# A change to a kernel

A Trainium2 kernel in raw Bass. Each change is traced through the code before it is run; then its result is given, and at the end why.

## The inputs

From the reference program:

~~~python
D_MODEL = 1024
BATCH = 1
SEQ = 256
DEPTH = 2
CHUNK = 64
EPS = 1e-6
GMLP_BLOCK = 128
A_HEADS = 4
A_WIDTH = D_MODEL // 2
A_HEAD_DIM = A_WIDTH // A_HEADS
POOL_WINDOWS = (2, 4, 8, 16)
B_GROUPS = len(POOL_WINDOWS)
B_WIDTH = D_MODEL // 2
B_GROUP_DIM = B_WIDTH // B_GROUPS
AB_IN_WIDTH = 2 * A_WIDTH + B_WIDTH
AB_OUT_WIDTH = A_WIDTH + B_WIDTH
RWKV_HEAD_DIM = 64
RWKV_HEADS = D_MODEL // RWKV_HEAD_DIM
DECAY_RANK = max(32, round(1.8 * D_MODEL ** 0.5 / 32) * 32)
AAA_RANK = max(32, round(1.8 * D_MODEL ** 0.5 / 32) * 32)
MV_RANK = max(32, round(1.3 * D_MODEL ** 0.5 / 32) * 32)
GATE_RANK = max(32, round(0.6 * D_MODEL ** 0.8 / 32) * 32)
GN_EPS = 64e-5
FFN_HIDDEN = ((8 * D_MODEL // 3 + 255) // 256) * 256
N_EVEN = (DEPTH + 1) // 2
N_ODD = DEPTH // 2
DEPTH_2 = 1
CONV_DIM = 1024
CONV_KERNEL = 31
N_HEADS = 8
QK_NOPE_DIM = 128
QK_ROPE_DIM = 64
V_HEAD_DIM = 128
Q_LORA_RANK = 384
KV_LORA_RANK = 256
ROPE_THETA = 10000.0
Q_BLOCK = 128
N_BRANCHES = 2
def setup_inputs(seed=0):
    out = dict(first_inputs(seed))
    for name, value in second_inputs(seed + 1).items():
        if name != "x":
            out[name + "_2"] = value
    return out
def setup_inputs(seed=0):
    import zlib
    import numpy as np
    out = dict(_drawn_inputs(seed))
    spreads = {}
    factors = {'ffn_norm': 2.889,
     'final_norm': 2.98,
     'sgu_gain': 6.13,
     'rwkv_w1': 8.0,
     'rwkv_w2': 8.0,
     'rwkv_a0': 3.2,
     'rwkv_a1': 3.386,
     'rwkv_a2': 3.439,
     'rwkv_k_k': 3.658,
     'rwkv_ln_w': 3.125,
     'rwkv_ln_b': 6.662,
     'b_ada_2': 3.875,
     'g_pre_mix_2': 7.677,
     'g_post_mix_2': 28.172,
     'g_pre_mlp_2': 24.687,
     'g_post_mlp_2': 30.048,
     'conv_b_2': 64.0,
     'conv_norm_g_2': 44.976,
     'conv_norm_b_2': 200.0,
     'q_norm_g_2': 8.0,
     'kv_norm_g_2': 8.0}
    for name, (base, spread) in spreads.items():
        noise = np.random.default_rng([zlib.crc32(name.encode()), seed]).standard_normal(out[name].shape)
        drawn = base * np.exp(spread * noise) if base else spread * noise
        out[name] = __import__('jax').numpy.asarray(drawn.astype(out[name].dtype))
    for name, factor in factors.items():
        out[name] = (out[name] * factor).astype(out[name].dtype)
    return out
~~~

## The kernel

This version passes the check below. Parts that the changes do not touch are left out, as marked.

~~~python
from contextlib import ExitStack
import numpy as np
import concourse.bass as bass
from concourse import mybir
F32 = mybir.dt.float32
F32R = mybir.dt.float32r
I32 = mybir.dt.int32
ACT = mybir.ActivationFunctionType
ALU = mybir.AluOpType
AX_X = mybir.AxisListType.X
P = 128
D = 1024
SEQ = 256
NT = SEQ // P
KT = D // P
EPS = 1e-6
GN_EPS = 64e-5
FFN = 2816
FC = 256
NFFN = FFN // FC
# ... lines 21 to 25 left out
HD = 64
CH = 64
# ... lines 28 to 30 left out
NOPE, ROPE, VD = 128, 64, 128
QL, KL = 384, 256
CK = 31
SLOT = 2048
# ... lines 35 to 87 left out
SHARED = {
    "ff_act": (("ffn0.act", 22), ("ffn1.act", 22), ("mlp.act", 16)),
    "ff_mT": (("ffn0.mT", 11), ("ffn1.mT", 11), ("mlp.mT", 16)),
    "ff_h": (("ffn0.h", 11), ("ffn1.h", 11), ("mlp.h", 16)),
    "ff_gh": (("ffn0.gh", 11), ("ffn1.gh", 11), ("mlp.gh", 16)),
    "ff_gl": (("ffn0.gl", 11), ("ffn1.gl", 11), ("mlp.gl", 16)),
    "dma_1": (("conv_rows", 16), ("wkv.a0", 128), ("fin_vec", 16)),
    "dma_2": (("more_masks", 16), ("wkv.a1", 128), ("post_vec", 32)),
# ... lines 96 to 109 stand in the diff
    "pe_10": (("rank_T", 4), ("at.s", 8)),
    "pe_11": (("logit", 8), ("at.T", 8)),
    "pe_12": (("cum", 1), ("conv_mm", 8)),
    "pe_18": (("ffn0.out", 3), ("ffn1.out", 3), ("ukv.k", 1), ("out.t", 4), ("mlp.out", 3)),
# ... lines 114 to 201 left out
def B(name):
    return BASE.get(name, 0)
IN_ORDER = (1, 2, 0)
OUT_ORDER = ((1, 1), (0, 1), (0, 0), (1, 0))
O_ORDER = ((0, 0), (1, 0), (0, 1), (1, 1))
class Plan:
    def __init__(self):
        self.uses, self.loads, self.next = [0, 0, 0], [0, 0, 0], 2
        self.order, self.at = [], {}
        self.spared = [0, 0, 0]
    def block(self, name, width=SLOT, dmas=1, slot=None, spare=False):
# ... lines 213 to 215 left out
        self.at[name] = (s, self.uses[s], self.loads[s], width)
# ... lines 217 to 220 left out
        self.at[name] = (list(self.uses), list(self.loads))
# ... lines 222 to 265 left out
def build(nc, A, masks_d, pool_d, out):
    plan = make_plan()
    ctx = ExitStack()
    with ctx:
        def sb(name, shape, dt=F32):
            return ctx.enter_context(nc.sbuf_tensor(name, shape, dt))
        sems = {}
        def S(name):
            name = HOME.get(name, name)
            if name not in sems:
                sems[name] = ctx.enter_context(nc.semaphore(name.replace(".", "_")))
            return sems[name]
# ... lines 278 to 285 left out
        xl, xl_plain = rounded("xl", [P, KT, SEQ])
        gh, gh_plain = rounded("gh", [P, 2, SEQ])
        gl, gl_plain = rounded("gl", [P, 2, SEQ])
        wide = sb("wide", [P, 11 * 2048])
# ... lines 290 to 296 left out
        side = sb("side", [P, D])
# ... lines 298 to 300 left out
        ones = sb("ones", [P, P])
# ... lines 302 to 307 left out
        ps = ctx.enter_context(nc.psum_tensor("ps", [P, 8, 512], F32))
        def W(i, off=0, n=2048):
            return wide[:, i * 2048 + off:i * 2048 + off + n]
        def W3(i, a, off=0, n=2048):
            return W(i, off, n).rearrange("p (a b) -> p a b", a=a)
        ident = masks[:, 0:P]
# ... lines 314 to 337 left out
        ccol, unused, first = sm(8), sm(1), sm(1)
        modc = sm(48)
        left, left_eps = sm(4), sm(4)
        sc1, sc2 = sm(8), sm(8)
# ... lines 342 to 400 left out
        block = ctx.enter_context(nc.Block())
        @block.sync
        def _(sp):
# ... lines 404 to 489 left out
            def load_ffn(l):
                uses, _ = plan.at[f"ffn{l}"]
                gate, up, down = A["ffn_w_gate"][l], A["ffn_w_up"][l], A["ffn_w_down"][l]
                def load_gu(c):
                    n0 = c * FC if isinstance(c, int) else sp.snap(c * FC)
# ... lines 495 to 519 left out
            def load_mlp():
                uses, _ = plan.at["mlp"]
                up, down = A["w_mlp_in_2"][0], A["w_mlp_out_2"][0]
                def load_up(s, c, use):
                    n0 = c * FC if isinstance(c, int) else sp.snap(c * FC)
# ... lines 525 to 551 left out
            sp.dma_start(W(6, 256, D)[0:CK, :], A["conv_w_2"][0]).then_inc(S("conv_rows"), 16)
            sp.dma_start(W3(4, 4, 0, 512), A["sgu_w_s"][0].rearrange("h i j -> i h j")).then_inc(S("sgu_w"), 16)
            sp.dma_start(W(4, 1536, 512), A["sgu_gain"][0].partition_broadcast(P)).then_inc(S("sgu_gain"), 16)
            load_block(plan.order[4])
            sp.dma_start(W3(4, 4, 1024, 512), A["pool_w"][0].rearrange("g c d -> c g d")).then_inc(S("mixw"), 16)
# ... lines 557 to 559 left out
            sp.dma_start(ccol, A["c_2"][0].rearrange("(p k) -> p k", k=KT)).then_inc(S("c_loaded"), 16)
            sp.dma_start(posi[:, :], A["positions_2"][0].rearrange("(t p) -> p t", p=P), allow_slow_non_contiguous=True).then_inc(S("pos"), 16)
            for name in plan.order[6:]:
                if name in ("ffn0", "ffn1"):
                    load_ffn(int(name[3]))
                elif name == "mlp":
# ... lines 566 to 568 left out
            for t in range(NT):
                for c in range(2):
                    sp.wait_ge(S("post2.add"), B("post2.add") + 2 * t + c + 1)
# ... lines 572 to 580 stand in the diff
            pool.wait_ge(S("ones"), B("ones") + 1)
            nc.gpsimd.memset(lowr[64:65, 0:2 * SEQ], 1.0).then_inc(S("lowr_one"), 1)
# ... lines 583 to 586 left out
            pool.wait_ge(S("near_unit"), B("near_unit") + 1)
            pool.wait_ge(S("wst"), B("wst") + 1)
# ... lines 589 to 600 stand in the diff
                return ap.rearrange("p (h c) -> p h c", c=HD)
            tmps = WKV_TMP(W, raw, xh_plain)
            def near_rows(g):
                blocks = tmps[g]["xt"].rearrange("p (y u b c) -> p y u b c", y=2, u=4, b=4)
                pairs = tmps[g]["xt"].rearrange("p (u n) -> p u n", u=8)
                rows = NEAR_ROWS(W, g // 2).rearrange("p (y g u c) -> p y g u c", y=2, g=2, u=4)[:, :, g % 2]
# ... lines 607 to 609 left out
                nc.gpsimd.tensor_tensor(rows, blocks[:, :, :, 0, :], blocks[:, :, :, 1, :], ALU.add).then_inc(S("near_rows"), 1)
            for hh in range(2):
                o, n0 = slice(512 * hh, 512 * hh + 512), B("fold") + 4 * hh
                for t in range(NT):
                    b0 = t * RH + 8 * hh
                    nc.gpsimd.tensor_tensor(by_head(BTERM(W, side, gh_plain, gl_plain, hh, t)), by_head(vv[:, t, o]),
                                            bon[:, b0:b0 + 8].unsqueeze(2).to_broadcast([P, 8, HD]), ALU.mult).then_inc(S("fold"), 1)
                pool.wait_ge(S("ln_vec"), B("ln_vec") + 32)
                for t in range(NT):
                    bt = BTERM(W, side, gh_plain, gl_plain, hh, t)
                    pool.wait_ge(S("fold"), n0 + 1 + t)
# ... lines 621 to 626 left out
            for hh in range(2):
                o, n0 = slice(512 * hh, 512 * hh + 512), B("fold") + 8 + 4 * hh
# ... lines 629 to 631 left out
                for t in range(NT):
                    bt = BTERM(W, side, gh_plain, gl_plain, hh, t)
                    pool.wait_ge(S("fold"), n0)
                    nc.gpsimd.tensor_tensor(bt, bt, GATE(xl_plain, hh, t), ALU.mult).then_inc(S("fold"), 1)
                for t in range(NT):
                    gate = GATE(xl_plain, hh, t)
                    pool.wait_ge(S("fold"), n0 + 1 + t)
                    nc.gpsimd.tensor_tensor(gate, gate, LN(wh_plain)[:, o], ALU.mult).then_inc(S("fold"), 1)
# ... lines 640 to 652 stand in the diff
                pe.matmul(o, lh, rh, start=start, stop=False)
# ... lines 654 to 657 left out
            def spin(bank, n):
                for _ in range(n):
                    pe.matmul(ps[:, bank, 0:P], ident, ident, start=True, stop=True)
            def arrive(name):
                s, use, _, _ = plan.at[name]
# ... lines 663 to 676 left out
            def linear(what, xname, n_chunks, xcount=0, n=512, free=None, after=None, by_tile=False, c0=0):
                for c in range(c0, n_chunks):
                    if free:
                        free(c)
                    o = [ps[:, 2 * t + c if by_tile else 2 * (c % 2) + t, 0:n] for t in range(NT)]
                    for k in range(2):
                        s = arrive((what, c, k))
                        if c == 0:
                            pe.wait_ge(S(xname), B(xname) + xcount + 4 * (k + 1))
                        half(s, range(4 * k, 4 * k + 4), o, n, k == 0, k == 1).then_inc(w_used[s], 1)
                        if after and (c, k) in after:
                            after[c, k]()
# ... lines 689 to 730 left out
            def ffn_loop(l, added):
                f = f"ffn{l}"
                uses, _ = plan.at[f]
                def gu_half(k, c, b):
                    pe.wait_ge(lo_ready[k], uses[k] + c + 1)
                    pe.wait_ge(lo_ready[k], uses[k] + 1)
                    m = half(k, range(4 * k, 4 * k + 4), [ps[:, b, :], ps[:, b + 1, :]], 512, k == 0, k == 1)
                    m.then_inc(w_used[k], 1)
                def body(i, first, before_last=False):
                    if not first:
                        pe.wait_ge(S(f + ".h"), B(f + ".h") + i + 1)
                    gu_half(0, i + 1, 4)
                    pe.wait_ge(S(f + ".h"), B(f + ".h") + i + 1)
                    pe.wait_ge(S(f + ".h"), B(f + ".h") + 1)
                    hidden_transposes(f)
                    gu_half(1, i + 1, 4)
                    pe.wait_ge(S(f + ".gl"), B(f + ".gl") + i + 1)
                    pe.wait_ge(lo_ready[2], uses[2] + i + 1)
                    pe.wait_ge(lo_ready[2], uses[2] + 1)
                    down_part(2, 0, first)
                    if before_last:
                        pe.wait_ge(S(f + ".h"), B(f + ".h") + i + 2)
                        hidden_transposes(f)
                    down_part(2, 1, first).then_inc(w_used[2], 1)
                pe.wait_ge(S(f + ".xl"), B(f + ".xl") + 4)
                pe.wait_ge(lo_ready[0], uses[0] + 1)
                m = half(0, range(0, 2), [ps[:, 0, :], ps[:, 1, :]], 512, True, False)
                pe.wait_ge(S(added), B(added) + 4)
                raw_transposes(f, (2, 3))
                m = half(0, range(2, 4), [ps[:, 0, :], ps[:, 1, :]], 512, False, False, 2)
                m.then_inc(w_used[0], 1)
                pe.wait_ge(S(f + ".xl"), B(f + ".xl") + 8)
                gu_half(1, 0, 0)
                body(0, True)
                with pe.Fori(1, NFFN - 2) as i:
                    body(i, False)
                body(NFFN - 2, False, True)
                pe.wait_ge(S(f + ".gl"), B(f + ".gl") + NFFN)
                pe.wait_ge(lo_ready[0], uses[0] + NFFN + 1)
                last_down(f)
# ... lines 771 to 806 left out
                def body(c, s_next, use_next):
                    pe.wait_ge(S("mlp.act"), B("mlp.act") + c)
                    pe.wait_ge(S("mlp.act"), B("mlp.act") + 1)
                    up_turned(s_next, use_next)
                    down(c)
# ... lines 812 to 1179 left out
            def next_state(hh, c):
# ... lines 1181 to 1184 left out
                for j in range(4):
                    for e in range(2):
                        rows, o = slice(64 * e, 64 * e + 64), slice(256 * hh + j * HD, 256 * hh + (j + 1) * HD)
                        m = pe.matmul(ps[rows, b, j * HD:(j + 1) * HD], f[rows, o], src[rows, o], start=True, stop=True)
                m.then_inc(S("state_F"), 1)
            def from_states(hh, t):
                pe.wait_ge(S("wkv.done"), B("wkv.done") + 2 * hh + t + 1)
                pe.wait_ge(S("state"), B("state") + 2 * hh + t + 1)
                for j in range(4):
                    for p in range(1 - t, 2):
                        src = WKV_S(W, side, 2 * t + p)
                        for e in range(2):
                            rows, o = slice(64 * e, 64 * e + 64), slice(256 * hh + j * HD, 256 * hh + (j + 1) * HD)
# ... lines 1198 to 1268 left out
            pe.wait_ge(S("mix1.add"), B("mix1.add") + 2)
# ... lines 1270 to 1296 stand in the diff
                arrive(("glu", 0, 1))
# ... lines 1298 to 1304 left out
            def glu_free(c):
                if c >= 2:
# ... lines 1307 to 1314 stand in the diff
                            m = turn(ps[:, 4 + c, j * SEQ + t * P:j * SEQ + (t + 1) * P],
# ... lines 1316 to 1322 stand in the diff
                for k in range(2):
                    s = arrive(("lat", n, k))
                    half(s, range(4 * k, 4 * k + 4), o, nw, k == 0, k == 1).then_inc(w_used[s], 1)
                    if (n, k) == (0, 0):
                        turn_u(3)()
            lat = W(3, 0, 2 * 704).rearrange("p (t n) -> p t n", t=NT)
            def turn_latents():
                pe.wait_ge(S("lat_n"), B("lat_n") + 4)
                pe.wait_ge(S("u_put"), B("u_put") + 4)
# ... lines 1332 to 1403 left out
            def scores(j):
                if j:
                    pe.wait_ge(S("at.sc"), B("at.sc") + 4 * j)
                for t in range(NT):
# ... lines 1408 to 1411 left out
                    for e in range(2):
                        rows = slice(64 * e, 64 * e + 64)
# ... lines 1414 to 1520 left out
        def _(act):
            n_chain = [0]
            def link(ins):
                ins.then_inc(S("act_chain"), 1)
                n_chain[0] += 1
                act.wait_ge(S("act_chain"), B("act_chain") + n_chain[0])
# ... lines 1527 to 1533 left out
            def split(*names):
                for name in names:
                    s, use, loaded, width = plan.at[name]
                    split_hi(s, use, loaded, width)
# ... lines 1538 to 1589 left out
            def ffn_loop(f, uses, loads, per, fn, before_gh=None, after_gh=None, after_first=None):
                def gu(k, c):
                    split_hi(k, uses[k] + c, loads[k] + per[k] * c + per[k])
                def body(i, last):
                    if last:
                        split_hi(0, uses[0] + NFFN, loads[0] + per[0] * NFFN + per[2])
                    else:
                        gu(0, i + 1)
                    act.wait_ge(w_used[1], uses[1] + i + 1)
                    if not isinstance(i, int):
                        act.wait_ge(S(f + ".h"), B(f + ".h") + i)
                        act.wait_ge(S(f + ".h"), B(f + ".h") + 1)
                    elif i > 0:
                        act.wait_ge(S(f + ".h"), B(f + ".h") + i)
                    for t in range(NT):
                        act.activation(silu[:, t, :], ps[:, FFN_BANK(i) + t, 0:FC], fn, scale=nrs[f][:, t:t + 1]).then_inc(S(f + ".act"), 1)
                    if not last:
                        gu(1, i + 1)
                    elif before_gh:
                        before_gh()
                    act.wait_ge(S(f + ".mT"), B(f + ".mT") + i + 1)
                    if not last:
                        act.wait_ge(w_used[2], uses[2] + i)
                    act.wait_ge(S(f + ".mT"), B(f + ".mT") + 1)
                    act.activation((xh if last else gh)[:, 0:2, :], ps[:, 6, :].rearrange("p (a n) -> p a n", a=2), ACT.Copy).then_inc(S(f + ".gh"), 1)
                    if not last:
                        split_hi(2, uses[2] + i, loads[2] + per[2] * i + per[2])
                    elif after_gh:
                        after_gh()
                for n in range(3):
                    body(n, False)
                    if after_first:
                        after_first(n)
                with act.Fori(3, NFFN - 1) as i:
                    body(i, False)
                body(NFFN - 1, True)
            def mlp_loop():
                uses, loads = plan.at["mlp"]
                free = [n - m for n, m in zip(uses, plan.spared)]
# ... lines 1629 to 1646 left out
                def body(c, s, use):
                    last = isinstance(c, int) and c == NMLP - 1
                    act.wait_ge(w_used[s], free[s] + use + 1)
                    act.wait_ge(w_used[s], free[s] + 1)
                    act.wait_ge(S("mlp.h"), B("mlp.h") + c)
                    act.wait_ge(S("mlp.h"), B("mlp.h") + 1)
                    act.activation(silu[:, :, :], ps[:, 4 + s, :].rearrange("p (a n) -> p a n", a=2), ACT.Relu).then_inc(S("mlp.act"), 1)
                    if last:
                        split_hi(0, uses[0] + NMLP // 2, loads[0] + 16 * (NMLP // 2) + 16)
                    elif not isinstance(c, int):
                        up(s, use + 1)
                    act.wait_ge(S("mlp.h"), B("mlp.h") + c + 1)
                    act.wait_ge(S("mlp.h"), B("mlp.h") + 1)
                    if not last:
                        act.wait_ge(w_used[2], free[2] + c)
                    act.activation((xh if last else gh)[:, 0:2, :], hmid[:, :, :], ACT.Copy).then_inc(S("mlp.gh"), 1)
                    if not last:
                        split_hi(2, uses[2] + c, loads[2] + 16 * c + 16, spared=plan.spared[2])
# ... lines 1665 to 1677 left out
            s0, _, loaded, _ = plan.at["ab_in", 1, 0]
# ... lines 1679 to 1687 left out
            s1, _, loaded, _ = plan.at["ab_in", 1, 1]
# ... lines 1689 to 1699 left out
            for t in range(NT):
                act.activation(za[:, t, AW:D], ps[:, t, :], ACT.Gelu, scale=nrs["mix0"][:, t:t + 1]).then_inc(S("v_ready"), 1)
# ... lines 1702 to 1706 left out
            for t in range(NT):
                act.activation(zb[:, t, :], ps[:, 2 + t, :], ACT.Copy, scale=nrs["mix0"][:, t:t + 1]).then_inc(S("zb_ready"), 1)
            split(("ab_in", 0, 1), ("ab_out", 1, 1), ("ab_out", 0, 1))
            used(act, ("ab_in", 0, 0))
            for b in range(2):
                act.wait_ge(S("yb_T"), B("yb_T") + b + 1)
                for j in range(2):
                    kt = 2 * b + j
                    act.activation(xh[:, kt, :], ps[:, 6 + b, j * SEQ:(j + 1) * SEQ], ACT.Identity,
                                   scale=col("pool_scale", kt)).then_inc(S("ab.yh"), 1)
            used(act, ("ab_in", 0, 1))
            for t in range(NT):
                act.activation(za[:, t, 0:AW], ps[:, t, :], ACT.Gelu, scale=nrs["mix0"][:, t:t + 1]).then_inc(S("u_ready"), 1)
            split(("ab_out", 0, 0))
            for b in range(2):
                act.wait_ge(S("ya_T"), B("ya_T") + b + 1)
# ... lines 1723 to 1725 left out
            u_, l_ = plan.at["ffn0"]
            split_hi(0, u_[0], l_[0] + 32)
            split_hi(1, u_[1], l_[1] + 32)
            norm_hi("ffn0", "ffn_norm", 0, kps=(0, 1))
# ... lines 1730 to 1737 stand in the diff
                if n == 2:
                    return
                w, i, a, b = ((rank_wa, 1, 0, RANK), (rank_wa, 4, RANK, 2 * RANK))[n]
                for kt in range(KT):
                    m = act.activation(w[1][:, kt, a:b], w[0][:, kt, a:b], ACT.Copy, scale=col("rwkv_mu", i * KT + kt))
# ... lines 1743 to 1747 left out
            ffn_loop("ffn0", u_, l_, (32, 32, 16), ACT.Silu, lambda: split(("k", 0, 0)), first_k_block, ranks_by_mix)
            for t in range(NT):
                act.wait_ge(S("ffn0.add"), B("ffn0.add") + 2 * (t + 1))
# ... lines 1751 to 1756 stand in the diff
                    kt = 4 * k + j
                    act.activation(hT_of["mix1"][:, kt, t * P:(t + 1) * P], turned("mix1", t, k)[:, j, :], ACT.Identity,
                                   scale=col("mix_norm", KT + kt)).then_inc(S("mix1.hA"), 1)
# ... lines 1760 to 1818 left out
            def decay_exps(n):
                buf = DECAY_BUF[n % 2]
# ... lines 1821 to 1828 left out
            for n in range(2 * NT):
                buf = DECAY_BUF[n % 2]
# ... lines 1831 to 1841 left out
            def bank(g, i):
# ... lines 1843 to 1940 left out
            for t in range(NT):
# ... lines 1942 to 1954 stand in the diff
            norm_std("ffn1", "mix1.add", 4)
            act.wait_ge(S("ffn1.rs"), B("ffn1.rs") + 1)
            def late_vectors(n):
                if n == 0:
                    act.dma_start(W(8, 0, D), A["final_norm"].partition_broadcast(P)).then_inc(S("fin_vec"), 16)
                    act.dma_start(W(6, 0, D), A["g_post_mix_2"][0].partition_broadcast(P)).then_inc(S("post_vec"), 16)
                    act.dma_start(W(6, D, D), A["g_post_mlp_2"][0].partition_broadcast(P)).then_inc(S("post_vec"), 16)
            def second_glu_block():
                sqrt_table()
                s, use, loaded, _ = plan.at["glu", 0, 1]
                act.wait_ge(raw_loaded[s], loaded)
                act.wait_ge(w_used[s], use)
                act.activation(wh[:, s, 0:1024], raw[:, s, 0:1024], ACT.Copy).then_inc(S("glu.half"), 1)
                act.activation(wh[:, s, 1024:SLOT], raw[:, s, 1024:SLOT], ACT.Copy).then_inc(hi_ready[s], 1)
            ffn_loop("ffn1", u_, l_, (32, 32, 16), ACT.Silu, lambda: split(("glu", 0, 0)), second_glu_block, late_vectors)
            for t in range(NT):
                act.wait_ge(S("ffn1.add"), B("ffn1.add") + 2 * (t + 1))
# ... lines 1972 to 1980 left out
            act.wait_ge(S("modc"), B("modc") + 1)
# ... lines 1982 to 1998 left out
            def u_put(c):
# ... lines 2000 to 2041 left out
            gates = wide[:, 6 * 2048:8 * 2048].rearrange("p (t n) -> p t n", t=NT)
# ... lines 2043 to 2163 left out
            u_, l_ = plan.at["mlp"]
# ... lines 2165 to 2210 left out
        def _(v):
            n_chain = [0]
            def link(ins):
                ins.then_inc(S("dve_chain"), 1)
                n_chain[0] += 1
                v.wait_ge(S("dve_chain"), B("dve_chain") + n_chain[0])
# ... lines 2217 to 2221 left out
            def split(*names):
                for name in names:
                    s, use, _, width = plan.at[name]
                    split_lo(s, use, width)
            def spare_lo(n):
                s, use, _, _ = plan.at["out", n, 1]
# ... lines 2228 to 2259 left out
            def modulated(name, t, k, scale, shift):
                v.wait_ge(S(name + ".T"), B(name + ".T") + 2 * t + k + 1)
                for j in range(4):
                    kt = 4 * k + j
# ... lines 2264 to 2274 stand in the diff
            def copy_lo(name, banks, kps=range(4)):
                for kp, b in enumerate(banks):
# ... lines 2277 to 2282 left out
            def down_done(f, uses, t, c):
                if (t, c) == (NT - 1, 1):
                    v.wait_ge(w_used[0], uses[0] + NFFN + 1)
# ... lines 2286 to 2291 left out
            def add_linear(lin, name, c, k=1):
                used(v, (lin, c, k))
# ... lines 2294 to 2320 stand in the diff
                    if not last:
                        ada(ride[0])
                        split_lo(1, uses[1] + i + 1)
                        ada(ride[1])
# ... lines 2325 to 2332 stand in the diff
                    if not last:
# ... lines 2334 to 2347 stand in the diff
                def rows_body(c):
# ... lines 2349 to 2357 left out
                    v.wait_ge(S("mlp.gh"), B("mlp.gh") + c + 1)
# ... lines 2359 to 2362 left out
                def body(c, s, use):
                    last = isinstance(c, int) and c == NMLP - 1
                    v.wait_ge(S("mlp.act"), B("mlp.act") + c + 1)
                    v.wait_ge(S("mlp.act"), B("mlp.act") + 1)
                    v.wait_ge(S("mlp.gl"), B("mlp.gl") + c)
                    v.wait_ge(S("mlp.gl"), B("mlp.gl") + 1)
                    v.tensor_tensor(hmid[:, :, :], silu[:, :, :], silu[:, :, :], ALU.mult).then_inc(S("mlp.h"), 1)
                    if last:
                        split_lo(0, uses[0] + NMLP // 2)
                    elif not isinstance(c, int):
                        split_lo(s, uses[s] + use + 1)
                    v.wait_ge(S("mlp.gh"), B("mlp.gh") + c + 1)
                    v.wait_ge(S("mlp.gh"), B("mlp.gh") + 1)
                    hi, lo = (xh, xl) if last else (gh, gl)
                    v.tensor_tensor(lo[:, 0:2, :], hmid[:, :, :], f32(hi[:, 0:2, :]), ALU.subtract).then_inc(S("mlp.gl"), 1)
                    if not last:
                        split_lo(2, uses[2] + c)
# ... lines 2380 to 2399 left out
            s1, use1, _, _ = plan.at["ab_in", 1, 1]
# ... lines 2401 to 2435 left out
            for t in range(NT):
                v.wait_ge(S("u_ready"), B("u_ready") + t + 1)
                v.wait_ge(S("spatial"), B("spatial") + t + 1)
# ... lines 2439 to 2449 left out
            split_lo(0, plan.at["ffn0"][0][0])
            add_linear("ab_out", "mix0.add", 0, 0)
            split_lo(1, plan.at["ffn0"][0][1])
            norm_lo("ffn0", "ffn_norm", 0, kps=(0, 1))
            add_linear("ab_out", "mix0.add", 1, 0)
            norm_lo("ffn0", "ffn_norm", 0, kps=(2, 3))
# ... lines 2456 to 2462 stand in the diff
                v.wait_ge(S("mix1.T"), B("mix1.T") + 2 * t + k + 1)
# ... lines 2464 to 2474 left out
            for t, c in ((0, 0), (0, 1), (1, 0)):
                add_down("ffn0", u_, t, c)
# ... lines 2477 to 2482 stand in the diff
            gained_turn(1, 1)
# ... lines 2484 to 2510 left out
            def key_half(c):
                o = slice(c * 512, (c + 1) * 512)
                v.tensor_tensor(kk[:, :, o], k[:, :, o], W(9, c * 512, 512).unsqueeze(1).to_broadcast([P, NT, 512]), ALU.mult).then_inc(S("kk"), 1)
# ... lines 2514 to 2561 left out
            for t in range(NT):
                for c in range(2):
                    n = 2 * t + c
                    o = slice(c * 512, (c + 1) * 512)
                    buf = DECAY_BUF[n % 2]
# ... lines 2567 to 2582 left out
            def bank(g, i):
# ... lines 2584 to 2832 left out
            split_lo(0, plan.at["ffn1"][0][0])
            norm_lo("ffn1", "ffn_norm", KT, kps=(0, 1))
            add_linear("o", "mix1.add", 1)
            split_lo(1, plan.at["ffn1"][0][1])
            norm_lo("ffn1", "ffn_norm", KT, kps=(2, 3))
            v.wait_ge(S("mix1.add"), B("mix1.add") + 4)
            row_scales("ffn1")
# ... lines 2840 to 2848 stand in the diff
            v.wait_ge(S("fin_vec"), B("fin_vec") + 16)
            for t in range(NT):
                for c in range(2):
                    add_down("ffn1", u_, t, c)
                    o = slice(c * 512, (c + 1) * 512)
                    v.wait_ge(S("ffn1.add"), B("ffn1.add") + 2 * t + c + 1)
# ... lines 2855 to 2861 stand in the diff
            v.wait_ge(S("pre.xD"), B("pre.xD") + 1)
# ... lines 2863 to 2865 left out
            modulated_lo("pre", 0, 1)
# ... lines 2867 to 2878 stand in the diff
            ub = lowr[:, 512:1024].rearrange("p (t n) -> p t n", t=NT)
            gb1, gb2 = GB1(W), side
            cv = W3(2, KT)
            taps = [(kt, k) for tiles in CONV_DVE for k in range(CK) for kt in tiles]
            step_of = {tap: n + 1 for n, tap in enumerate(taps)}
            def conv(n):
                for _ in range(min(n, len(taps))):
# ... lines 2886 to 2888 left out
                    if k == 0:
                        v.wait_ge(S("u_put"), B("u_put") + kt // 2 + 1)
                        m = v.tensor_scalar(cv[:, kt, :], src, w, col("conv_b_2", kt), ALU.mult, ALU.add)
                    else:
                        v.wait_ge(S("conv_step"), B("conv_step") + step_of[kt, k - 1])
# ... lines 2894 to 2905 stand in the diff
                link(v.tensor_copy(posf, posi[:, :]))
# ... lines 2907 to 2920 left out
            for c in range(4):
                for t in range(NT):
                    v.wait_ge(S("glu_s"), B("glu_s") + 2 * c + t + 1)
                    v.tensor_tensor(W(U_AT[c][0], U_AT[c][1] + t * 256, 256), ps[:, 2 * (c % 2) + t, 0:256], ub[:, t, :], ALU.mult)\
                     .then_inc(S("glu"), 1)
# ... lines 2926 to 3109 left out
            u_ = plan.at["mlp"][0]
# ... lines 3111 to 3150 left out
def GB1(W):
    return W(10, 1024, D)
# ... lines 3153 to 3165 left out
DECAY_BUF = (3, 9)
# ... lines 3167 to 3169 left out
def U_PAD(wide):
    n = SEQ + CK - 1
    return wide[:, 0:KT * n].rearrange("p (a n) -> p a n", a=KT)
CONV_PE = 2
# ... lines 3174 to 3177 left out
def DIAGS(W):
# ... lines 3179 to 3187 stand in the diff
def HALF(g):
# ... lines 3189 to 3192 left out
def BK(wide, g, h, x, n):
    c = 2048 + (((g % 2) * (RH // 2) + h // 2) * 2 + x) * P + (h % 2) * HD
    return wide[:, c:c + n]
def E2(wide, t, i, n=1):
# ... lines 3197 to 3202 left out
    half = p ^ (crossed & (q // 2))
# ... lines 3204 to 3250 left out
        consts.append(nc.dram_tensor(name, a.shape, F32, kind="ExternalInput").ap())
# ... lines 3252 to 3255 left out
~~~

## The check

Each version is built for the chip and then run in the instruction-level simulator with its race detector on. The run must end, and the outputs must be finite and agree with the reference within bounds. A version can fail by a data race, a semaphore race, a deadlock, NaN or inf, wrong values, a read of memory that it has not written, or a refusal by the build. The simulator fills memory that was never written with NaN and refuses most reads of bytes that still belong to an earlier tile.

## Change 1, to the kernel above

~~~diff
--- before.py
+++ after.py
@@ -96,14 +96,15 @@
     "dma_3": (("x_loaded", 16), ("near_stored", 32)),
     "dma_4": (("sgu_w", 16), ("near_loaded", 32)),
     "dma_5": (("x_first", 16), ("sgu_gain", 16), ("inverse_stored", 32)),
+    "dma_6": (("ada_stored", 16), ("ada_tree", 112), ("mod_in", 32), ("gate_stored", 16), ("gate_tree", 112), ("gate_in", 32)),
     "pool_1": (("ones", 1), ("fold", 16)),
     "pool_2": (("lowr_one", 1), ("near_zero", 1), ("near_unit", 1), ("near_rows", 8)),
     "pe_1": (("cols_T", 1), ("y_T", 4)),
     "pe_2": (("conv_T", 1), ("wst_T", 1), ("rw.T", 4)),
     "pe_3": (("mix0.T", 4), ("ffn1.T", 4)),
-    "pe_4": (("spatial", 2), ("mod_T", 2)),
+    "pe_4": (("spatial", 2),),
     "pe_5": (("pooled_T", 2), ("pre.T", 4)),
-    "pe_6": (("yb_T", 2), ("gates_T", 1)),
+    "pe_6": (("yb_T", 2),),
     "pe_7": (("ya_T", 2), ("u_T", 4)),
     "pe_8": (("ffn0.T", 4), ("lq.T", 3)),
     "pe_9": (("mix1.T", 4), ("ro_T", 3)),
@@ -572,9 +573,11 @@
                     sp.dma_start(out[0, t * P:(t + 1) * P, c * 512:(c + 1) * 512], h[:, t, c * 512:(c + 1) * 512]).then_inc(S("stored"), 16)
             sp.wait_ge(S("stored"), B("stored") + 64)
         ada_src = A["w_ada_2"][0].rearrange("(p k) n -> p k n", k=KT)
-        NADA = 6 * D // 256
-        ada_raw = [W3(w, KT) for w in (7, 9, 3, 4)]
-        ada_acc = wide[:, 0:6 * D]
+        ada_loaded = [S(f"ada{i}") for i in range(3)]
+        def ada_raw(j):
+            return W3((7, 2, 3)[j % 3] if j < NADA_EARLY else (7, 9, 3)[j % 3], 4)
+        ada_md = nc.dram_tensor("ada_sums", (P, 4 * D), F32).ap()
+        gate_md = nc.dram_tensor("gate_sums", (P, 2 * D), F32).ap()
         @block.gpsimd
         def _(pool):
             nc.gpsimd.memset(ones[:, :], 1.0).then_inc(S("ones"), 1)
@@ -589,12 +592,36 @@
             pool.wait_ge(S("lowr_one"), B("lowr_one") + 1)
             nc.gpsimd.memset(W3(4, 4, 512, 512)[64:128, :, 0:64], 0.0).then_inc(S("wst_masked"), 1)
             def load_ada(j):
-                for b in range(2):
-                    n0 = ADA_AT(2 * j + b)
-                    pool.dma_start(ada_raw[2 * (j % 2) + b], ada_src[:, :, n0:n0 + 256])\
-                        .then_inc(S(f"ada{2 * (j % 2) + b}"), 16)
+                block, k = ADA_PLACE(j)
+                n0 = ADA_COLS[block]
+                pool.dma_start(ada_raw(j), ada_src[:, 4 * k:4 * k + 4, n0:n0 + 512]).then_inc(ada_loaded[j % 3], 16)
+            def load_next_ada(j):
+                pool.wait_ge(S("ada_step"), 8 * ((j - 3) // 2) + 7 + (j - 3) % 2)
+                load_ada(j)
+            def partition_sums(md, acc, name):
+                n = acc.shape[1]
+                pool.dma_start(md, acc).then_inc(S(name + "_stored"), 16)
+                pool.wait_ge(S(name + "_stored"), B(name + "_stored") + 16)
+                rows = md.rearrange("p (a n) -> p a n", n=D)
+                for i in range(7):
+                    m = P >> (i + 1)
+                    pool.dma_start(rows[0:m], rows[m:2 * m], accum_op=ALU.add, max_dma_last_dim=4 * D).then_inc(S(name + "_tree"), 16)
+                    pool.wait_ge(S(name + "_tree"), B(name + "_tree") + 16 * (i + 1))
+            pool.wait_ge(S("wst_masked"), B("wst_masked") + 1)
+            pool.wait_ge(S("ya_T"), B("ya_T") + 2)
+            for j in range(3):
+                load_ada(j)
+            pool.wait_ge(S("acc_zero"), B("acc_zero") + 2)
+            for n in range(2):
+                pool.dma_start(wide[0:1, n * 2 * D:(n + 1) * 2 * D], A["b_ada_2"][:, n * 3 * D:(n * 3 + 2) * D]).then_inc(S("acc_bias"), 16)
+            for j in range(3, NADA_EARLY):
+                load_next_ada(j)
+            pool.wait_ge(S("ada_step"), 4 * NADA_EARLY)
+            partition_sums(ada_md, wide[:, 0:4 * D], "ada")
+            for n in range(2):
+                pool.dma_start(modc[:, 3 * n * KT:(3 * n + 2) * KT], ada_md[0, n * 2 * D:(n + 1) * 2 * D].rearrange("(k p) -> p k", p=P),
+                               allow_slow_non_contiguous=True).then_inc(S("mod_in"), 16)
             vv = W3(6, NT)
-            pool.wait_ge(S("wst_masked"), B("wst_masked") + 1)
             pool.wait_ge(S("scaled"), B("scaled") + 16)
             pool.wait_ge(S("rkv"), B("rkv") + 12)
             def by_head(ap):
@@ -640,13 +667,17 @@
             pool.wait_ge(S("wkv.done"), B("wkv.done") + NG)
             pool.wait_ge(S("wkv.st"), B("wkv.st") + NG)
             pool.wait_ge(S("y_gated"), B("y_gated") + 2)
-            load_ada(0)
-            load_ada(1)
+            for j in range(NADA_EARLY, NADA_EARLY + 3):
+                load_ada(j)
             pool.wait_ge(S("acc_zero"), B("acc_zero") + 3)
-            pool.dma_start(ada_acc[0:1, :], A["b_ada_2"]).then_inc(S("acc_bias"), 16)
-            for j in range(2, NADA // 2):
-                pool.wait_ge(S("ada_step"), B("ada_step") + 16 * (j - 1))
-                load_ada(j)
+            for n, m_ in enumerate((2, 5)):
+                pool.dma_start(wide[0:1, n * D:(n + 1) * D], A["b_ada_2"][:, m_ * D:(m_ + 1) * D]).then_inc(S("acc_bias"), 16)
+            for j in range(NADA_EARLY + 3, NADA):
+                load_next_ada(j)
+            pool.wait_ge(S("ada_step"), 4 * NADA)
+            partition_sums(gate_md, wide[:, 0:2 * D], "gate")
+            for n, dst in enumerate((GB1(W), side[:, :])):
+                pool.dma_start(dst, gate_md[0, n * D:(n + 1) * D].partition_broadcast(P)).then_inc(S("gate_in"), 16)
         @block.tensor
         def _(pe):
             def mm3(o, lh, ll, rh, rl, start, stop):
@@ -1270,27 +1301,12 @@
             raw_transposes("ffn1", (0, 1))
             o_part(1, 1, 1)
             ffn_loop(1, "mix1.add")
-            def modulation_columns(parts, bank):
-                for m_ in parts:
-                    for kt in range(KT):
-                        m = pe.matmul(ps[:, bank, m_ * KT + kt:m_ * KT + kt + P], ada_acc[:, m_ * D + kt * P:m_ * D + (kt + 1) * P],
-                                      ones[:, :], start=True, stop=True)
-                m.then_inc(S("mod_T"), 1)
-            def gate_rows():
-                pe.wait_ge(S("u_put"), B("u_put") + 1)
-                for n, m_ in enumerate((2, 5)):
-                    for c in range(2):
-                        m = pe.matmul(ps[:, 4 + 2 * n + c, :], ones[:, :], ada_acc[:, m_ * D + c * 512:m_ * D + (c + 1) * 512],
-                                      start=True, stop=True)
-                m.then_inc(S("gates_T"), 1)
             def first_glu():
                 o = [ps[:, t, :] for t in range(NT)]
-                pe.wait_ge(S("ada_step"), B("ada_step") + 8 * NADA)
-                pe.wait_ge(S("ffn1.add"), B("ffn1.add") + 2)
-                modulation_columns((0, 1), 0)
+                spin(7, 12)
                 tile_transposes("pre", 0)
-                modulation_columns((3, 4), 1)
                 s0, s1 = arrive(("glu", 0, 0)), plan.at["glu", 0, 1][0]
+                spin(7, 8)
                 pe.wait_ge(S("pre.xl"), B("pre.xl") + 2)
                 quarter(s0, range(0, 4), 0, o[0], True, False)
                 tile_transposes("pre", 1)
@@ -1307,8 +1323,6 @@
                     pe.wait_ge(S("glu"), B("glu") + 2 * (c - 1))
             def turn_u(c):
                 def turns():
-                    if c:
-                        pe.wait_ge(S("gates"), B("gates") + 4)
                     pe.wait_ge(S("glu"), B("glu") + 2 * (c + 1))
                     for j in range(2):
                         for t in range(NT):
@@ -1316,7 +1330,7 @@
                                      W(U_AT[c][0], U_AT[c][1] + t * 256 + j * P, P))
                     m.then_inc(S("u_T"), 1)
                 return turns
-            linear("glu", "pre.xl", 4, c0=1, free=glu_free, after={(1, 0): turn_u(0), (1, 1): gate_rows, (2, 0): turn_u(1), (3, 0): turn_u(2)})
+            linear("glu", "pre.xl", 4, c0=1, free=glu_free, after={(1, 0): turn_u(0), (2, 0): turn_u(1), (3, 0): turn_u(2)})
             for n, nw in ((0, QL), (1, KL + ROPE)):
                 pe.wait_ge(S("glu"), B("glu") + 2 * (n + 3))
                 o = [ps[:, 2 * (n % 2) + t, 0:nw] for t in range(NT)]
@@ -1730,8 +1744,12 @@
             norm_hi("ffn0", "ffn_norm", 0, kps=(2, 3))
             norm_std("ffn0", "mix0.add", 4)
             act.wait_ge(S("ffn0.rs"), B("ffn0.rs") + 1)
+            def zeros(i):
+                act.activation(W3(i, 16), ident.unsqueeze(1).to_broadcast([P, 16, P]), ACT.Copy, scale=0.0).then_inc(S("acc_zero"), 1)
             def ranks_by_mix(n):
                 if n == 0:
+                    zeros(0)
+                    zeros(1)
                     act.wait_ge(S("c_loaded"), B("c_loaded") + 16)
                     act.activation(ccol, ccol, ACT.Silu).then_inc(S("c_act"), 1)
                     act.wait_ge(S("rw_w1"), B("rw_w1") + 48)
@@ -1751,6 +1769,7 @@
                 row_square("mix1", h[:, t, :], t, W3(2, NT)[:, t, :])
                 act.wait_ge(S("mix1.sq"), B("mix1.sq") + t + 1)
                 act.activation(nsd["mix1"][:, t:t + 1], nss["mix1"][:, t:t + 1], ACT.Sqrt, bias=eps).then_inc(S("mix1.std"), 1)
+            act.wait_ge(S("ada_stored"), B("ada_stored") + 16)
             for t, k in ((0, 1), (1, 0)):
                 act.wait_ge(S("mix1.T"), B("mix1.T") + 2 * t + k + 1)
                 for j in range(4):
@@ -1942,13 +1961,9 @@
                 group_std(1, t)
             copy_hi("rw", RW_BANKS, (2, 3))
             split(("o",) + O_ORDER[3])
-            def zeros(i):
-                act.activation(W3(i, 16), ident.unsqueeze(1).to_broadcast([P, 16, P]), ACT.Copy, scale=0.0).then_inc(S("acc_zero"), 1)
             u_, l_ = plan.at["ffn1"]
             zeros(0)
             split_hi(0, u_[0], l_[0] + 32)
-            zeros(1)
-            zeros(2)
             norm_hi("ffn1", "ffn_norm", KT, kps=(0, 1))
             split_hi(1, u_[1], l_[1] + 32)
             norm_hi("ffn1", "ffn_norm", KT, kps=(2, 3))
@@ -2264,11 +2279,9 @@
                     v.tensor_scalar(hT_of[name][:, kt, t * P:(t + 1) * P], turned(name, t, k)[:, j, :], scale[:, kt:kt + 1],
                                     shift[:, kt:kt + 1], ALU.mult, ALU.add).then_inc(S(name + ".hT"), 1)
             def modulation(n, m_, scale, gain):
-                v.wait_ge(S("mod_T"), B("mod_T") + n + 1)
-                link(v.tensor_copy(modc[:, m_ * KT:(m_ + 2) * KT], ps[:, n, m_ * KT:(m_ + 2) * KT]))
+                v.wait_ge(S("mod_in"), B("mod_in") + 32)
                 v.scalar_tensor_tensor(out=scale, in0=modc[:, (m_ + 1) * KT:(m_ + 2) * KT], scalar=1.0, in1=cols[:, ROWS[gain]:ROWS[gain] + KT],
                                        op0=ALU.add, op1=ALU.mult).then_inc(S("modc"), 1)
-                v.wait_ge(S("modc"), B("modc") + n + 1)
             def modulated_lo(name, t, k):
                 o, tk = slice(4 * k, 4 * k + 4), slice(t * P, (t + 1) * P)
                 v.tensor_tensor(xl[:, o, tk], hT_of[name][:, o, tk], f32(xh[:, o, tk]), ALU.subtract).then_inc(S(name + ".xl"), 2)
@@ -2294,27 +2307,30 @@
                 for t in range(NT):
                     o = slice(c * 512, (c + 1) * 512)
                     v.tensor_tensor(h[:, t, o], h[:, t, o], ps[:, 2 * c + t, :], ALU.add).then_inc(S(name), 1)
-            ada_left = [(j, k, b) for j in range(NADA // 2) for k in range(KT) for b in range(2)]
+            ada_left = [(q, k, b) for q in range(NADA // 2) for k in range(4) for b in range(2)]
             def ada(count):
-                for _ in range(min(count, len(ada_left))):
-                    j, k, b = ada_left.pop(0)
-                    buf, n = 2 * (j % 2) + b, 16 * j + 2 * k + b
+                for _ in range(count):
+                    q, k, b = ada_left.pop(0)
+                    j, n = 2 * q + b, 8 * q + 2 * k + b
+                    block, half = ADA_PLACE(j)
                     if k == 0:
-                        v.wait_ge(S(f"ada{buf}"), B(f"ada{buf}") + 16 * (j // 2 + 1))
-                    else:
-                        v.wait_ge(S("ada_step"), B("ada_step") + n - 1)
-                    o = ada_acc[:, ADA_AT(2 * j + b):ADA_AT(2 * j + b) + 256]
-                    v.scalar_tensor_tensor(out=o, in0=ada_raw[buf][:, k, :], scalar=ccol[:, k:k + 1], in1=o,
+                        v.wait_ge(ada_loaded[j % 3], 16 * (j // 3 + 1))
+                    if n == 0:
+                        v.wait_ge(S("c_act"), B("c_act") + 1)
+                        v.wait_ge(S("acc_bias"), B("acc_bias") + 32)
+                    elif n >= 2:
+                        v.wait_ge(S("ada_step"), n - 1)
+                    o = wide[:, (block % 8) * 512:(block % 8) * 512 + 512]
+                    v.scalar_tensor_tensor(out=o, in0=ada_raw(j)[:, k, :], scalar=ccol[:, 4 * half + k:4 * half + k + 1], in1=o,
                                            op0=ALU.mult, op1=ALU.add).then_inc(S("ada_step"), 1)
-            def ffn_loop(f, uses, ride=(0, 0, 0, 0), before_gl=None):
+            def ffn_loop(f, uses, rides, before_gl=None):
                 def body(i, last):
+                    ride = rides[i]
                     split_lo(0, uses[0] + i + 1)
-                    if not (isinstance(i, int) and i == 0):
+                    if i:
                         v.wait_ge(S(f + ".mT"), B(f + ".mT") + i)
                     for t in range(NT):
                         v.wait_ge(S(f + ".act"), B(f + ".act") + i * 2 + t + 1)
-                        if not isinstance(i, int):
-                            v.wait_ge(S(f + ".act"), B(f + ".act") + 1)
                         m = v.scalar_tensor_tensor(out=hmid[:, t, :], in0=ps[:, FFN_BANK(i) + t, FC:2 * FC], scalar=nrs[f][:, t:t + 1],
                                                    in1=silu[:, t, :], op0=ALU.mult, op1=ALU.mult)
                     m.then_inc(S(f + ".h"), 1)
@@ -2325,8 +2341,6 @@
                     elif before_gl:
                         before_gl()
                     v.wait_ge(S(f + ".gh"), B(f + ".gh") + i + 1)
-                    if not isinstance(i, int):
-                        v.wait_ge(S(f + ".gh"), B(f + ".gh") + 1)
                     hi, lo = (xh, xl) if last else (gh, gl)
                     v.tensor_tensor(lo[:, 0:2, :], ps[:, 6, :].rearrange("p (a n) -> p a n", a=2), f32(hi[:, 0:2, :]), ALU.subtract)\
                      .then_inc(S(f + ".gl"), 1)
@@ -2334,14 +2348,8 @@
                         ada(ride[2])
                         split_lo(2, uses[2] + i)
                         ada(ride[3])
-                body(0, False)
-                if any(ride):
-                    for i in range(1, NFFN - 1):
-                        body(i, False)
-                else:
-                    with v.Fori(1, NFFN - 1) as i:
-                        body(i, False)
-                body(NFFN - 1, True)
+                for i in range(NFFN):
+                    body(i, i == NFFN - 1)
             def mlp_loop():
                 uses, _ = plan.at["mlp"]
                 free = [n - m for n, m in zip(uses, plan.spared)]
@@ -2456,7 +2464,7 @@
             v.wait_ge(S("mix0.add"), B("mix0.add") + 4)
             row_scales("ffn0")
             v.wait_ge(S("ffn0.rs"), B("ffn0.rs") + 1)
-            ffn_loop("ffn0", plan.at["ffn0"][0], before_gl=lambda: split(("k", 0, 0)))
+            ffn_loop("ffn0", plan.at["ffn0"][0], RIDE0, before_gl=lambda: split(("k", 0, 0)))
             u_ = plan.at["ffn0"][0]
             hT, xx = W3(0, KT), W3(1, KT)
             def gained_turn(t, k):
@@ -2477,6 +2485,7 @@
             v.wait_ge(S("ffn0.add"), B("ffn0.add") + 2)
             normed("mix1", 0)
             add_down("ffn0", u_, 1, 1)
+            v.wait_ge(S("ada_stored"), B("ada_stored") + 16)
             gained_turn(0, 0)
             v.wait_ge(S("ffn0.add"), B("ffn0.add") + 4)
             normed("mix1", 1)
@@ -2840,9 +2849,10 @@
             v.wait_ge(S("ffn1.rs"), B("ffn1.rs") + 1)
             upad = U_PAD(wide)
             u_ = plan.at["ffn1"][0]
-            v.wait_ge(S("c_act"), B("c_act") + 1)
-            v.wait_ge(S("acc_bias"), B("acc_bias") + 16)
-            ffn_loop("ffn1", u_, (5, 7, 3, 5), before_gl=lambda: split(("glu", 0, 0)))
+            modulation(0, 0, sc1, "g_pre_mix_2")
+            modulation(1, 3, sc2, "g_pre_mlp_2")
+            v.wait_ge(S("acc_bias"), B("acc_bias") + 64)
+            ffn_loop("ffn1", u_, RIDE1, before_gl=lambda: split(("glu", 0, 0)))
             s_glu = plan.at["glu", 0, 1][0]
             v.wait_ge(S("glu.half"), B("glu.half") + 1)
             v.tensor_tensor(wl[:, s_glu, 0:1024], raw[:, s_glu, 0:1024], f32(wh[:, s_glu, 0:1024]), ALU.subtract)
@@ -2855,7 +2865,7 @@
                     v.tensor_tensor(u_fin[:, t, o], h[:, t, o], W(8, c * 512, 512), ALU.mult).then_inc(S("fin.u"), 1)
             v.wait_ge(S("fin.u"), B("fin.u") + 4)
             normed("pre", 0)
-            modulation(0, 0, sc1, "g_pre_mix_2")
+            v.wait_ge(S("modc"), B("modc") + 2)
             modulated("pre", 0, 0, sc1, modc)
             v.wait_ge(S("pre.hT"), B("pre.hT") + 4)
             v.tensor_copy(xh[:, 0:4, 0:P], hT_of["pre"][:, 0:4, 0:P]).then_inc(S("pre.xD"), 1)
@@ -2867,12 +2877,12 @@
             s_, use_, _, _ = plan.at["glu", 0, 1]
             v.wait_ge(hi_ready[s_], use_ + 1)
             v.tensor_tensor(wl[:, s_, 1024:SLOT], raw[:, s_, 1024:SLOT], f32(wh[:, s_, 1024:SLOT]), ALU.subtract).then_inc(lo_ready[s_], 1)
-            modulation(1, 3, sc2, "g_pre_mlp_2")
             modulated("pre", 1, 1, sc1, modc)
             for k in range(2):
                 v.wait_ge(S("pre.xh"), B("pre.xh") + 2 + k)
                 modulated_lo("pre", 1, k)
             split(("glu", 1, 0))
+            v.wait_ge(S("gate_stored"), B("gate_stored") + 16)
             v.memset(upad[:, :, 0:CK - 1], 0.0)
             v.wait_ge(S("fin.root"), B("fin.root") + 1)
             v.reciprocal(nrs["fin"], nss["fin"]).then_inc(S("fin.rs"), 1)
@@ -2894,12 +2904,12 @@
                         m = v.scalar_tensor_tensor(out=cv[:, kt, :], in0=src, scalar=w, in1=cv[:, kt, :], op0=ALU.mult, op1=ALU.add)
                     m.then_inc(S("conv_step"), 1)
             def gain_rows():
-                v.wait_ge(S("gates_T"), B("gates_T") + 1)
+                v.wait_ge(S("gate_in"), B("gate_in") + 32)
                 v.wait_ge(S("post_vec"), B("post_vec") + 32)
                 for n, dst in enumerate((gb1, gb2)):
                     for b in range(2):
                         o = slice(b * 512, (b + 1) * 512)
-                        v.tensor_tensor(dst[:, o], ps[:, 4 + 2 * n + b, :], W(6, n * D + b * 512, 512), ALU.mult).then_inc(S("gates"), 1)
+                        v.tensor_tensor(dst[:, o], dst[:, o], W(6, n * D + b * 512, 512), ALU.mult).then_inc(S("gates"), 1)
             split(("glu", 1, 1))
             def angles():
                 v.wait_ge(S("pos"), B("pos") + 16)
@@ -3179,9 +3189,16 @@
     return [W(8, o, P) for o in range(0, TAP_BATCH * P, P)], [W(3, o, P) for o in range(0, TAP_BATCH * P, P)]
 def DIAG_BATCH(W, i, n):
     return W((8, 3)[i % 2], 0, n * P).rearrange("p (k a c) -> p k a c", a=CONV_PE, c=CH)
-def ADA_AT(n):
-    return (n * 256 + 2 * D) % (6 * D)
+ADA_COLS = (0, 512, D, D + 512, 3 * D, 3 * D + 512, 4 * D, 4 * D + 512, 2 * D, 2 * D + 512, 5 * D, 5 * D + 512)
+NADA = 24
+NADA_EARLY = 16
+def ADA_PLACE(j):
+    q, b = j // 2, j % 2
+    block = 2 * (q // 2) + b
+    return block, q % 2
 T_BANK = {"mix1": (4, 6), "pre": (4, 6), "pre2": (6, 0)}
+RIDE0 = [(0, 0, 0, 0), (2, 2, 2, 2)] + [(2, 2, 1, 2)] * 8 + [(0, 0, 0, 0)]
+RIDE1 = [(1, 1, 1, 1)] * 8 + [(0, 0, 0, 0)] * 3
 NG = 4
 def HEADS(g, q, e=0):
     return 8 * (g // 2) + 2 * q + e
~~~

### Trace

1. The hunks in order.
- SHARED: a new `dma_6` holds ada_stored 16, ada_tree 112, mod_in 32, gate_stored 16, gate_tree 112, gate_in 32. `mod_T` and `gates_T` go.
- Ada set-up: three load semaphores, raw blocks of 4x512 in slots 7,2,3 (j<16) then 7,9,3, and two DRAM scratch tensors.
- Pool: 16 early loads during ffn0, a DRAM accumulate tree, and loads into `modc`. After mix1 come 8 more loads, a second tree, and gate rows into `GB1(W)` and `side`.
- PE: the ones-matmuls go, `spin(7, …)` comes in, and the `gates` wait leaves `turn_u`.
- ACT: `zeros(0)`, `zeros(1)` move into ffn0; one `ada_stored` wait is added; ffn1 keeps only `zeros(0)`.
- DVE: `modulation` reads `modc`; `ada` is reindexed; ffn loops are unrolled with RIDE0/RIDE1; `ada_stored` and `gate_stored` waits are added; `gain_rows` works in place.
- Helpers: `ADA_COLS`, `NADA`, `ADA_PLACE`.

2. Ride counts. RIDE0 is 0, then 8, then eight times 7, then 0: 64 steps over 1+1+8+1 = 11 entries, and NFFN = 2816/256 = 11. RIDE1 is 8·4 = 32 over 11 entries. The list `ada_left` has 12·4·2 = 96, so `pop` never meets an empty list. `4 * NADA_EARLY` = 64 and `4 * NADA` = 96 match.

3. Placement. j=0,1 are blocks 0,1 half 0; j=2,3 are blocks 0,1 half 1; j=16 has q=8, block 8. Half h loads k-rows 4h..4h+3 and is scaled by `ccol[:, 4*half+k]`. Blocks 0..3 cover source columns 0..2047 in wide 0..2047; 4..7 cover 3D..5D in wide 2048..4095. Blocks 8..11 wrap to 0..2047 with columns 2D.. and 5D... The bias DMAs use the same layout: `n*3*D:(n*3+2)*D` early, m=2,5 late. The values agree.

4. Does a raw buffer get reloaded too soon? Buffer j-3 ends at step 8q'+6+b', count 8q'+7+b', which is the value in `load_next_ada`. j=3 waits 7; j=10 waits 8·3+7+1 = 32, and j'=7 has q'=3, b'=1, count 32. j=23 waits 87, and j'=20 has q'=10, count 87. j=16 takes slot 9, j=17 slot 3, j=18 slot 7, issued after `wkv.done` and `y_gated`, when all early steps are over. Closed.

5. Load semaphores. j=16 uses ada1: earlier users 1,4,7,10,13 give 80, and the wait is 16·6 = 96. Each semaphore has one DMA in flight, because j+3 waits for steps that consumed j. That satisfies the Trainium skill's warning on DMA engines about two flights sharing one semaphore. The waits drop `B(...)`; a non-zero base would have to stand in the omitted rows of SHARED, which are not visible.

6. Accumulator hazards. Steps n and n-2 share a block within a pair; `wait_ge(S("ada_step"), n - 1)` means step n-2 has completed, n=8 against n=6 included. Step 0 waits `acc_bias` 32, whose DMAs follow `acc_zero` 2, and `c_act`. Late steps follow `acc_bias` 64, whose DMAs follow `acc_zero` 3. Closed.

7. Could this start-up deadlock? DVE reaches step 0 in body 1, after `ffn0.act` 3. ACT issues that activation after `ranks_by_mix(0)`, which contains both `zeros` calls and `c_act`. Pool needs only `ya_T` 2, the zeros and earlier setup. Pool then waits `ada_step` 7, 8, …, while DVE's steps need loads already issued: steps 8,9 need j=2,3, and j=3 needs 7 steps. No cycle. Pool's later `scaled` and `rkv` work merely starts after; ACT and DVE wait `ada_stored`, which needs no mix1 result.

8. The shared dma_6 semaphore has bases 0, 16, 128, 160, 176, 288. Each tree level is waited at full count before the next. Is mod_in (to 160) separated from gate_stored (to 176)? Pool does not wait for mod_in, but it waits `ada_step` 96, and DVE performs steps 65..96 only after `v.wait_ge(S("mod_in"), B("mod_in") + 32)`. Ordered. gate_in ends at 320 and is waited whole.

9. The tree. Level i adds rows m..2m-1 onto 0..m-1, from 64 down to 1, disjoint ranges, with a completion wait between levels. The Trainium skill's DMA engines page gives accumulation to GpSimd-issued DMAs and requires a wait between accumulates of the same bytes; both hold. The view has 1024 fp32 last, 4096 bytes; how the builder reads `max_dma_last_dim=4 * D` is not visible. Row 0 is the 128-partition sum. `(k p) -> p k` puts column kt·128+p at modc column kt, the former layout, with 16 columns at 0 and 16 at 24.

10. Overwriting wide 0..4095 after the early sum: DVE waits `ada_stored` before `gained_turn(0, 0)`, ACT before its turns into hT. ACT's `row_square` into slot 2 follows `ffn0.add`, which DVE raises after all 64 steps. Occupants of slots 0..3 and 7 during ffn0 are mostly in omitted lines; ACT has waited `ya_T` 2 before its zeros, as pool does before its loads.

11. Late sum. `upad` spans 8·286 = 2288 columns; its memset follows `gate_stored`. ACT's `u_put` needs `u_T`, PE needs `glu`, and DVE raises `glu` after that wait. The place of `hT_of["pre"]` is not printed, so whether it touches slot 0 earlier cannot be settled.

12. Gate rows into `side` and `GB1`. The DMA follows `ada_step` 96 in ffn1; `from_states` reads of `side` come before o and ffn1. `gain_rows` waits `gate_in` 32 and works in place with SBUF operands. Other users of slot 10 columns 1024.. are omitted.

13. PE removals. `turn_u` for c≥1 waited `gates` because gate_rows had filled banks 4..7; those matmuls are gone, so banks 5..7 hold only consumed pre transposes. The removed `ffn1.add` wait protected bank 0; the next write there follows `pre.xl` 2, behind all add_down reads. `spin` writes bank 7 before `tile_transposes("pre", 1)` fills 6,7; the bodies of the ffn1 loop use 0..6. No reader overlaps.

14. `modulation` lost its `link` and its own wait. Each call reads DMA-written modc behind mod_in; `sc1` is read by DVE after `modc` 2 and by ACT after `modc` 1, the first increment of an in-order engine. Nothing stale.

15. Weighing. Counts, layouts, the semaphore chain and the PSUM banks all hold in the printed lines. The riskiest new access is the late accumulator in slot 0, still being stored while the pre norm runs; `v.wait_ge(S("gate_stored"), B("gate_stored") + 16)` closes it for `upad`. Unseen slot occupants leave some room for a data race. The forecast is that it will pass.

Verdict before the run: it passes the check (chance of passing: 75 in 100).

### Result

The version passed the check. It also gave the right result on a Trainium2 chip.

## Why change 1 passed

A near version deadlocked:

~~~text
DeadlockException: Deadlock detected!
simulate(): machine quiescent with 5 timeline(s) still parked — deadlock:
  Core 0: ACT waits for PE, PE waits for DVE, DVE waits for ACT.
  The program has branches, so an instruction said to be still to come may never run.
  Core 0: ACT is stuck at I-5563 (EventSemaphore, just before kernel.py:1631): ff_mT (Sem177) is 0 and must be >= 1. PE I-1072 (Matmult, kernel.py:747) would add 1, but comes 29 instructions after I-1042, where PE is stuck; 9 more instructions would add to it.
[cut]
~~~

From that version to this one (the hunks that bear on the fault; 6 others are left out):

~~~diff
--- before.py
+++ after.py
@@ -2316,11 +2313,14 @@
                     q, k, b = ada_left.pop(0)
                     j, n = 2 * q + b, 8 * q + 2 * k + b
-                    (block, half), (buf, use) = ADA_PLACE(j), ADA_BUF(j)
+                    block, half = ADA_PLACE(j)
                     if k == 0:
-                        v.wait_ge(S(buf), B(buf) + 16 * (use + 1))
-                    if n >= 2:
+                        v.wait_ge(ada_loaded[j % 3], 16 * (j // 3 + 1))
+                    if n == 0:
+                        v.wait_ge(S("c_act"), B("c_act") + 1)
+                        v.wait_ge(S("acc_bias"), B("acc_bias") + 32)
+                    elif n >= 2:
                         v.wait_ge(S("ada_step"), n - 1)
                     o = wide[:, (block % 8) * 512:(block % 8) * 512 + 512]
-                    v.scalar_tensor_tensor(out=o, in0=ada_raw[buf][:, k, :], scalar=ccol[:, 4 * half + k:4 * half + k + 1], in1=o,
+                    v.scalar_tensor_tensor(out=o, in0=ada_raw(j)[:, k, :], scalar=ccol[:, 4 * half + k:4 * half + k + 1], in1=o,
                                            op0=ALU.mult, op1=ALU.add).then_inc(S("ada_step"), 1)
             def ffn_loop(f, uses, rides, before_gl=None):
@@ -2465,6 +2465,4 @@
             row_scales("ffn0")
             v.wait_ge(S("ffn0.rs"), B("ffn0.rs") + 1)
-            v.wait_ge(S("c_act"), B("c_act") + 1)
-            v.wait_ge(S("acc_bias"), B("acc_bias") + 32)
             ffn_loop("ffn0", plan.at["ffn0"][0], RIDE0, before_gl=lambda: split(("k", 0, 0)))
             u_ = plan.at["ffn0"][0]
~~~

The easiest place to break was the start of ffn0. `c_act` and both `zeros` calls stand in `ranks_by_mix(0)`, which ACT runs only after its `body(0)`. That body waits for `ffn0.mT`, which needs PE's hidden transposes, and PE waits for `ffn0.h` from DVE. DVE must therefore raise `ffn0.h` in its own first body before it waits for anything made in `ranks_by_mix(0)`.

The passing version puts the `c_act` and `acc_bias` 32 waits under `if n == 0:` in `ada`. `RIDE0[0]` is `(0, 0, 0, 0)`, so step 0 falls in body 1, after that body's `.h` increment.

The near version had the two waits before `ffn_loop("ffn0", …)`. Its message gives the cycle "ACT waits for PE, PE waits for DVE, DVE waits for ACT", with ACT stuck on `ff_mT` at 0, needing 1. DVE's own wait is cut off; it is likely `c_act`, the first of the two. `acc_bias` would block as well, through Pool's wait on `acc_zero` 2.

The rule comes from the code and the message: a wait may not precede, on its engine, work that the awaited increment depends on. The changed buffer and semaphore names do not explain the cycle.

The trace in hindsight. The forecast was right. Step 7 decided it: it put DVE's step 0 in body 1 and ACT's `c_act` and zeros before `ffn0.act` 3. It did not spell out that DVE's body 0 has already given the `ffn0.h` that ACT's first body needs.

The counts 64, 32, 96, 87 and 320 recount correctly.

Steps 5, 10, 11, 12 and 13 rested partly on left-out lines: the semaphore bases, the slot occupants, the place of `hT_of["pre"]`, other users of slot 10, and the PSUM banks of the ffn1 loop; step 9 rested on how the builder reads `max_dma_last_dim`. The pass in the race-checking simulator leaves no reported fault at those places. The correct chip result is one further run and proves no ordering.

To carry over. When work is slipped into a loop shared by several engines, check that its first wait stands after the increment that lets the other engine reach the awaited one, and not before the loop where that increment is made inside it.
